# A change to a kernel

A Trainium2 kernel in raw Bass. Each change is traced through the code before it is run; then its result is given, and at the end why.

## The inputs

From the reference program:

~~~python
D_MODEL = 2048
BATCH = 1
SEQ = 256
DEPTH = 1
D_RNN = 2048
RNN_BLOCKS = 16
RNN_BLOCK_W = D_RNN // RNN_BLOCKS
CONV_W = 4
LRU_C = 8.0
HEAD_DIM = 128
HEADS_PER_GROUP = 8
DILATED_GROUPS = ((128, 1), (512, 4), (2048, 16))
N_GROUPS = len(DILATED_GROUPS)
N_ATTN_HEADS = N_GROUPS * HEADS_PER_GROUP
D_QKV = N_ATTN_HEADS * HEAD_DIM
D_ATTN_OUT = HEADS_PER_GROUP * HEAD_DIM
ATTN_BLOCK = 128
ROPE_THETA = 500000.0
ROT_DIM = HEAD_DIM // 4
NORM_EPS = 1e-6
SPLIT_SIZES = (D_RNN, D_RNN, D_QKV, D_QKV, D_QKV, D_ATTN_OUT, D_MODEL, D_MODEL)
D_IN_TOTAL = 2 * D_RNN + 3 * D_QKV + D_ATTN_OUT + 2 * D_MODEL
DEPTH_2 = 2
CHUNK = 64
Q_BLOCK = 128
EPS = 1e-6
N_BRANCH = 3
BRANCH_WIDTH = D_MODEL // 2
A_NOPE = 128
A_ROPE = 64
A_V = 128
A_HEADS = BRANCH_WIDTH // A_V
A_Q_RANK = D_MODEL // 4
A_KV_RANK = D_MODEL // 8
A_ROPE_THETA = 10000.0
B_DK = 64
B_DV = 128
B_HEADS = BRANCH_WIDTH // B_DV
B_ROT = B_DK // 4
B_ROPE_THETA = 500000.0
C_DH = 128
C_LEFT_CHUNKS = 8
def setup_inputs(seed=0):
    out = dict(first_inputs(seed))
    for name, value in second_inputs(seed + 1).items():
        if name != "x":
            out[name + "_2"] = value
    return out
def setup_inputs(seed=0):
    import zlib
    import numpy as np
    out = dict(_drawn_inputs(seed))
    spreads = {}
    factors = {'b_rg': 8.0,
     'b_ig': 8.0,
     'ln_post_g': 3.62,
     'g_pre_2': 6.128,
     'a_g_cq_2': 8.0,
     'a_g_ckv_2': 8.0,
     'a_g_q_2': 8.0,
     'a_g_k_2': 8.0,
     'b_g_q_2': 8.0,
     'b_g_k_2': 8.0,
     'b_lam_2': 3.01,
     'b_g_sub_2': 8.0,
     'c_g_q_2': 8.0,
     'c_g_k_2': 8.0,
     'c_rel_bias_2': 6.784}
    for name, (base, spread) in spreads.items():
        noise = np.random.default_rng([zlib.crc32(name.encode()), seed]).standard_normal(out[name].shape)
        drawn = base * np.exp(spread * noise) if base else spread * noise
        out[name] = jnp.asarray(drawn.astype(out[name].dtype))
    for name, factor in factors.items():
        out[name] = (out[name] * factor).astype(out[name].dtype)
    return out
~~~

## The kernel

This version passes the check below. Parts that the changes do not touch are left out, as marked.

~~~python
from contextlib import ExitStack
import numpy as np
import concourse.bass as bass
from concourse import mybir
F32 = mybir.dt.float32
F32R = mybir.dt.float32r
ALU = mybir.AluOpType
ACT = mybir.ActivationFunctionType
AX = mybir.AxisListType
P = 128
S = 256
D = 2048
NT = D // P
UC = 2048
CH = 256
NCH = D // CH
# ... lines 17 to 20 left out
RNN_X, RNN_G, QKV, D_QKV = 0, 2048, 4096, 3072
Q1, K1, V1 = QKV, QKV + D_QKV, QKV + 2 * D_QKV
Z1 = QKV + 3 * D_QKV
G_RNN, G_ATT = Z1 + 1024, Z1 + 1024 + D
D_IN1 = G_ATT + D
A_CQ, A_CKV, A_KR, A_Z = 0, 512, 768, 832
B_Q = A_Z + 1024
B_K, B_V, B_Z = B_Q + 1024, B_Q + 2048, B_Q + 3072
C_Q = B_Q + 4096
C_K, C_V, C_Z = C_Q + 1024, C_Q + 2048, C_Q + 3072
GATE = C_Q + 4096
D_IN2 = GATE + 3 * D
V_PRE, V_CW, V_CB, V_BR, V_BI, V_LAM, V_POST, N_V1 = 0, 16, 80, 96, 112, 128, 144, 160
W_PRE, W_CQ, W_CKV, W_AQN, W_AQR, W_AKN, W_AKR = 0, 16, 20, 22, 23, 24, 25
W_BQ, W_BK, W_BS, W_QC, W_KC, W_LI, W_1LI, N_V2 = 26, 27, 28, 29, 30, 31, 32, 33
ROT_HALF = {"1": 16, "B": 8}
T_C, T_S, T_R, T_M, N_TAB = 0, 256, 512, 640, 640 + 1152
T_RG = T_M + 384
def events(text):
    out = []
    for word in text.split():
        what = word.rstrip("0123456789-")
        first, _, last = word[len(what):].partition("-")
        out += [(what, j) for j in range(int(first or 0), int(last or first or 0) + 1)]
    return out
# ... lines 46 to 64 stand in the diff
SIDE = {
    "RX": {4: AGAIN, 10: FIRST | FIFTH, 11: FIRST | FIFTH, 12: FIRST},
# ... lines 67 to 74 stand in the diff
SCALE = {"1": 128 ** -0.5, "A": 192 ** -0.5, "B": 64 ** -0.5, "C": 128 ** -0.5}
UNITS = {"1": 24, "A": 6, "B": 12, "C": 12}
def units(kind):
    return UNITS[kind]
def chunk_of_unit(kind):
    if kind == "A":
        return {0: [0], 2: [1, 2], 3: [3], 5: [4]}
    return {j: [j // 2] for j in range(1, units(kind), 2)}
CHUNKS = {"1": 12, "A": 5, "B": 6, "C": 6}
U_RX, U_RG, U_GR, U_YR, U_P1 = 0, 16, 32, 48, 64
C_RX, C_RG, C_GR, C_YR, C_P1 = 0, 8, 16, 24, 32
U_YA = U_P1 + PAIRS * units("1")
C_YA = C_P1 + PAIRS * CHUNKS["1"]
U_WO, C_WO = U_YA + 8, C_YA + 8
U_L, C_L = U_WO + 16, C_WO + 8
LU = {"A": 16}
LC = {"A": 8}
LU_BR, LC_BR = {}, {}
for _k, _n in (("A", "B"), ("B", "C"), ("C", None)):
    LU_BR[_k] = LU[_k] + PAIRS * units(_k)
    LC_BR[_k] = LC[_k] + PAIRS * CHUNKS[_k]
    if _n:
        LU[_n], LC[_n] = LU_BR[_k] + 8, LC_BR[_k] + 8
LU_WO, LC_WO = LU_BR["C"] + 8, LC_BR["C"] + 8
LU_N, LC_N = LU_WO + 16, LC_WO + 8
PI = {"A": 0, "B": 1, "C": 2}
# ... lines 101 to 112 left out
    def done(self, ins):
        ins.then_inc(self.sem, 1)
        self.n += 1
        self.eng.wait_ge(self.sem, self.base + self.n)
# ... lines 117 to 124 left out
def build(nc, xT, w_in, w_gate, w_rnn, w_att, w_o, w_in2, w_uq, w_ukv, w_br, w_out2,
          vec1, vec2, blam, consts, tabs, bias_c, outT):
    ctx = ExitStack()
    with ctx:
# ... lines 129 to 134 left out
        hT = sb("hT", NT * 512, F32R)
        uT = sb("uT", NT * 512, F32R)
        xres = sb("xres", NT * S)
        with nc.sbuf_tensor("mix_r", [P, 10 * S], F32R) as mix_r:
            sq_a = [mix_r[:, 5 * S * h:5 * S * h + 5 * S].rearrange("p (t n) -> p t n", n=S) for h in range(2)]
        mix = sb("mix", NT * S)
        gat = sb("gat", NT * S)
# ... lines 142 to 148 left out
        pg = ctx.enter_context(nc.psum_tensor("pg", [P, 4 * 512], F32))
# ... lines 150 to 157 left out
        g3 = gat[:, :].rearrange("p (t n) -> p t n", n=S)
        cr = corr[:, :].rearrange("p (s t n) -> p s t n", s=2, n=S)
        pg3 = pg[:, :].rearrange("p (b n) -> p b n", n=512)
# ... lines 161 to 170 left out
        sums_of_r = {"B": u3[:, 15, P:2 * P], "C": u3[:, 15, 0:P]}
# ... lines 172 to 192 left out
        hi_done, lo_done, half_done = sem("hi_done"), sem("lo_done"), sem("half_done")
        corr_copied, evac_done = sem("corr_copied"), sem("evac_done")
        bank_done, bank_copied, bank_stored = sem("bank_done"), sem("bank_copied"), sem("bank_stored")
        act_steps, dve_steps = sem("act_steps"), sem("dve_steps")
# ... lines 197 to 223 left out
        def schedule(text):
            slots = {c: [] for c in range(2 * NCH)}
            for c, steps in enumerate(text.split("|")):
# ... lines 227 to 231 left out
        rec_dve = schedule("conv0 || conv1 | e0 ix0 | conv2 | b0 scan0 e1 ix1 | conv3 | ix2 | e2 b1 scan1 | "
                           "ix3 b2 scan2 | e3 | b3 scan3 | out0 out1 | out2 lo0 | out3 lo1 | lo2 lo3")
# ... lines 234 to 250 left out
        def transposed(kind, e):
            if kind == "1":
                return pa3[:, 0:3, 0:SM], pt_1.rearrange("p (m n) -> p m n", m=3)
            if kind == "B" or e == 0:
# ... lines 255 to 269 left out
        def _(sp):
# ... lines 271 to 319 left out
            with sp.Fori(0, PAIRS) as p:
                u = U_P1 + p * units("1")
                for part, base in enumerate((Q1, K1, V1)):
# ... lines 323 to 337 left out
            product(w_o, 0, U_WO)
            for l in range(2):
# ... lines 340 to 352 left out
                for c, col in enumerate(cols):
# ... lines 354 to 374 left out
                for kind, q0 in (("B", B_Q), ("C", C_Q)):
                    if kind == "B":
                        sp.wait_ge(u_ready, 2 * (PAIRS + 12 * l + 4))
                        sp.dma_start(tab[:, :], tabs[2]).then_inc(tab_landed, 16)
                    with sp.Fori(0, PAIRS) as p:
                        u = ul + LU[kind] + p * units(kind)
                        for part in range(4):
                            for j in range(2):
                                wide2(u + 2 * part + j, j, q0 + 1024 * part + p * CH, 1024 * j)
                            if part == 2 and kind == "C":
# ... lines 385 to 396 left out
            for c in range(NCH - 1):
                sp.wait_ge(evac_done, C_L + 2 * LC_N - NCH + c + 3)
                sp.dma_start(x_out[:, 2 * c:2 * c + 2, :], x3[:, 2 * c:2 * c + 2, :]).then_inc(out_stored, 16)
            sp.wait_ge(bank_stored, 1)
            sp.dma_start(x_out[:, NT - 2, :], x3[:, NT - 2, :]).then_inc(out_stored, 16)
            sp.wait_ge(evac_done, C_L + 2 * LC_N + 2)
            sp.dma_start(x_out[:, NT - 1, :], x3[:, NT - 1, :]).then_inc(out_stored, 16)
            sp.wait_ge(out_stored, 16 * (NCH + 1))
        @block.tensor
        def _(pe):
# ... lines 407 to 428 left out
            def feature_major(b, subs, wh, wl, op, ks, start, stop, base, side):
                return in_order(
                    ks, subs, side,
                    lambda k, s: mm(pg3[:, b + s, :], wh[k - base][:, s * P:s * P + P], op[:, k, :], start and k == ks[0], False),
                    lambda k, s: mm(pg3[:, b + s, S:], wl[k - base][:, s * P:s * P + P], op[:, k, 0:S], False,
                                    stop and k == ks[-1]))
            def token_major(b, hiw, both, op, ks, start, stop, base, side):
                return in_order(
                    ks, 2, side,
                    lambda k, s: mm(pg3[:, b + s, :], op[:, k, s * P:s * P + P], both[k - base], start and k == ks[0], False),
                    lambda k, s: mm(pg3[:, b + s, S:], op[:, k, S + s * P:S + s * P + P], hiw[k - base], False,
# ... lines 440 to 450 left out
            def opening(u0, c0, tiles_ready, first_parts, weights_parts=None, summed=None):
                for q in range(4):
                    wh, wl = split_view(q % 2, CH)
                    for h in range(2):
                        if weights_parts is None or (q, h) != (0, 0):
                            pe.wait_ge(lo_done, 2 * (u0 + q) + h + 5)
                        if q == 0:
                            pe.wait_ge(evac_done, c0 + h + 1)
                        parts = [range(4 * q, 4 * q + 2), range(4 * q + 2, 4 * q + 4)] if q or h else first_parts
                        for n, ks in enumerate(parts):
# ... lines 461 to 464 left out
                            ins = feature_major(2 * h, 2, wh, wl, u3, ks, q == 0 and n == 0, q == 3 and n == len(parts) - 1,
                                                4 * q - 4 * h, FIRST)
                        ins.then_inc(half_done, 1)
                        if summed is not None and (q, h) == (3, 0):
                            summed()
            def unit(u, j, c, cj, op, first, last, form="f", subs=2, ready=None, halves=(0, 1), first_parts=None, side=()):
                base = 0 if first else 8
                if form == "k":
                    base, first, last = 0, True, True
# ... lines 474 to 476 left out
                for h in halves:
                    pe.wait_ge(lo_done, 2 * u + h + 5)
                    if first and h == 0 and c is not None:
                        pe.wait_ge(evac_done, c + 1)
                    start, stop = first and h == 0, last and h == 1
# ... lines 482 to 484 left out
                    for n, ks in enumerate(parts):
# ... lines 486 to 494 left out
                    ins.then_inc(half_done, 1)
            def product(u0, c0, op, ready, by_bank=False):
                for j in range(2):
                    for k in range(2):
                        unit(u0 + 2 * j + k, k, c0 + j, j, op, k == 0, k == 1,
                             ready=(lambda ks: ready(ks[0] // 4)) if j == 0 else None,
                             side=FIRST | FIFTH if j == 0 else ())
# ... lines 502 to 511 left out
            def last_unit_by_bank(u, op):
                wh, wl = split_view(1, CH)
                pe.wait_ge(lo_done, 2 * u + 6)
                for s in range(2):
                    col = slice(s * P, s * P + P)
                    for k in range(8, 16):
                        mm(pg3[:, 2 + s, :], wh[k - 8][:, col], op[:, k, :], False, False)
                        ins = mm(pg3[:, 2 + s, S:], wl[k - 8][:, col], op[:, k, 0:S], False, k == 15)
                    if s == 0:
                        ins.then_inc(bank_done, 1)
                ins.then_inc(half_done, 2)
# ... lines 523 to 572 left out
            def squares_sum(kind, l):
                pe.wait_ge(ones_ready, l + 1)
                if kind == "A":
                    for h in range(2):
                        mm(pa3[:, 2, 0:S], sums_of_r["B"], sq_a[h][:, 2, :], h == 0, h == 1)
                for b in range(2):
                    for h in range(2):
                        part = sq_a[h][:, 3 * b:3 * b + 2, :].rearrange("p t n -> p (t n)") if kind == "A" else \
                            u3[:, 8 + 2 * h + b, :]
                        ins = mm(pa3[:, b, :], sums_of_r["B" if kind == "B" else "C"], part, h == 0, h == 1)
# ... lines 583 to 600 left out
            def scores(kind, e):
                blocks = [(m, tq) for m in range(MAPS[kind]) for tq in (0, 1)]
                if kind == "B":
                    blocks = [(0, 1), (1, 1), (0, 0), (1, 0)]
                for m, tq in blocks:
# ... lines 606 to 608 left out
                    else:
                        h = slice(64 * m, 64 * m + 64) if kind == "B" else slice(0, P)
# ... lines 611 to 614 left out
            def transposes(kind, e):
                sc, (out, _) = score_cols(kind, e), transposed(kind, e)
                for m in range(3 if kind == "1" else 1):
                    for b, col in enumerate((S, 0, P)):
# ... lines 619 to 635 left out
            def queries(b, u):
                wh, wl = apart_view(0, 768)
                for out, a in ((pg3[:, b, 0:S], 0), (pg3[:, b, S:], P), (pg3[:, b + 1, 0:S], 2 * P)):
# ... lines 639 to 641 left out
                ins.then_inc(half_done, 2)
            def keys_and_values(b, u):
                wh, wl = apart_view(0, 512)
                for e in range(2):
                    for k in range(2):
                        w = [x[k][:, S * e:S * e + P] for x in (wh, wl)]
                        ins = three_terms(pg3[:, b, e * S:e * S + S], *w, u3[:, 12 + k, 0:S], u3[:, 12 + k, S:], k == 0, k == 1)
                ins.then_inc(a_part, 1)
                vh, vl = ([x.rearrange("p (e n) -> p e n", e=2)[:, :, P:S] for x in w] for w in (wh, wl))
                for t in range(2):
                    for k in range(2):
                        xh, xl = (u3[:, 12 + k, a + t * P:a + t * P + P] for a in (0, S))
                        ins = three_terms(pg3[:, b + 1, t * S:t * S + S], xh, xl, vh[k], vl[k], k == 0, k == 1)
                ins.then_inc(half_done, 2)
            def pair(kind, l, p, u, c, bank=0):
# ... lines 657 to 661 left out
                for what, j in EVENTS[kind]:
                    if kind == "A" and what in "uh":
                        n, halves = (j, (0, 1)) if what == "u" else (j // 2, (j % 2,))
                        near, far = bank, 2 - bank
                        if n == 0:
                            pe.wait_ge(a_ready, l + 1)
                            pe.wait_ge(lo_done, 2 * u + 6)
                            pe.wait_ge(evac_done, c + 1)
                            queries(near, u)
                        elif n == 2:
                            pe.wait_ge(lo_done, 2 * (u + 2) + 6)
                            pe.wait_ge(evac_done, c + 3)
                            keys_and_values(near, u)
                        else:
                            cc, at = (3, far) if n < 4 else (4, near)
                            if n in (1, 4) and 0 in halves:
                                pe.wait_ge(evac_done, c + (2 if n == 1 else 5))
# ... lines 679 to 686 left out
                    elif what == "norm":
                        pe.wait_ge(sq_ready, pi - 4 + 1)
                        squares_sum(kind, l)
                    elif what == "rot":
                        pe.wait_ge(rope_gain, l + 1)
                        pe.wait_ge(evac_done, c + 3)
# ... lines 693 to 701 left out
                    elif what == "t":
                        pe.wait_ge(probs_ready, 2 * pi + j + 1)
                        if j and kind == "B":
# ... lines 705 to 715 left out
            half_product(U_YA, C_YA, 2 * PAIRS, (FIRST, FIRST))
            product(U_WO, C_WO, h3, lambda q: pe.wait_ge(mix_ready, 1 + q), by_bank=True)
            post_sum()
            for l in range(2):
# ... lines 720 to 739 left out
                for kind in "ABC":
# ... lines 741 to 744 left out
                            pair(kind, l, p, ul + LU[kind] + p * units(kind), cl_ + LC[kind] + p * CHUNKS[kind], 2 * n)
                    half_product(ul + LU_BR[kind], cl_ + LC_BR[kind], 2 * (PAIRS + 12 * l + 4 * PI[kind] + PAIRS),
                                 {"A": (FIRST, ()), "B": ((), ()), "C": (FIRST, FIRST)}[kind])
                product(ul + LU_WO, cl_ + LC_WO, h3, lambda q: pe.wait_ge(mix_ready, 4 * l + 5 + q),
                        by_bank=l == 1)
        @block.scalar
        def _(act):
            steps = Steps(act, act_steps)
            rope_keys_passed = [0]
            def hi_rope_keys(u, j, l):
                for h in range(2):
                    act.wait_ge(half_done, 2 * u + h - 3)
                    act.wait_ge(kr_landed[j][h], 32 * (l + 1))
                    nc.scalar.activation(part(j, 0, h, 0, 512), kr_raw[:, j, h, :], ACT.Copy).then_inc(hi_done, 1)
            def hi(u0, j, halves=(0, 1), n=UC // 2):
                landed = 8 * u0 + 16 * (j // 2 + 1 - rope_keys_passed[0])
                for h in halves:
                    if not (isinstance(u0, int) and u0 + j < 2):
                        act.wait_ge(half_done, 2 * (u0 + j) + h - 3)
                    act.wait_ge(raw_landed[j % 2][h], landed)
                    a = h * UC // 2
                    nc.scalar.activation(part(j, 0, h, 0, n), raw[:, bass.ds(j % 2 * UC + a, n)], ACT.Copy)\
                        .then_inc(hi_done, 1)
            def copy_corr(u_last, c, cj, n=2, skipped=0, halves=2):
                act.wait_ge(half_done, 2 * u_last + halves)
                act.wait_ge(evac_done, c + 1)
                b = 2 * (cj % 2)
                nc.scalar.activation(cr[:, cj % 2, 0:n, :], pg3[:, b:b + n, S:], ACT.Copy)\
                    .then_inc(corr_copied, 1 + skipped)
            def copy_corr_by_bank(u_last, c, n):
                act.wait_ge(bank_done, n + 1)
                act.wait_ge(evac_done, c + 1)
                nc.scalar.activation(cr[:, 1, 0, :], pg3[:, 2, S:], ACT.Copy).then_inc(bank_copied, 1)
                act.wait_ge(half_done, 2 * u_last + 2)
                nc.scalar.activation(cr[:, 1, 1, :], pg3[:, 3, S:], ACT.Copy).then_inc(corr_copied, 1)
            def product(u0, c0, gates=None):
                with act.Fori(0, NCH // 2) as i:
                    if gates is not None:
                        gate_sigmoid(i, c0, gates)
                    for j in range(2):
                        hi(u0 + 4 * i, 2 * j + 2)
                        copy_corr(u0 + 4 * i + 2 * j + 1, c0 + 2 * i + j, j)
                        hi(u0 + 4 * i, 2 * j + 3)
            def half_product(u0, c0, g0, last):
                gate_sigmoid(0, c0, g3)
                for i in range(NCH // 2):
                    for j in range(2):
                        copy_corr(u0 + 2 * i + j, c0 + 2 * i + j, j)
                        hi(u0 + 2 * i, j + 2)
                        if j == 0 and i < NCH // 2 - 1:
                            gate_sigmoid(i + 1, c0, g3)
                    if last:
                        act.wait_ge(merged, g0 + 2 * i + 2)
                        nc.scalar.activation(h3[:, bass.ds(4 * i, 4), 0:S], m3[:, bass.ds(4 * i, 4), :], ACT.Copy)\
                            .then_inc(mix_hi, 1)
            def exp_table():
                act.preload_act_table_set("natural_log_exp_and_others")
            def rsqrt(out, mean, scale, sem_=None):
                steps.done(nc.scalar.activation(out, mean, ACT.Ln, bias=eps, scale=scale))
# ... lines 804 to 821 left out
            def gate_sigmoid(i, c0, gates):
                act.wait_ge(evac_done, c0 + 2)
                gt = gates[:, bass.ds(4 * i, 4), :]
                nc.scalar.activation(gt, gt, ACT.Sigmoid).then_inc(g_sig, 1)
            def recurrence(step, q):
                r, i, _, mq = rec(q)
                if step == "tap":
                    xc = rec(q)[2]
                    act.wait_ge(evac_done, C_RG + 2)
# ... lines 831 to 865 left out
                elif step == "gs":
                    act.wait_ge(evac_done, C_RG + 2 * q + 2 + 2)
                    act.wait_ge(rc_scan, q // 2 + 2)
                    nc.scalar.activation(rec_gate[q], g3[:, quarters[q], :], ACT.Sigmoid).then_inc(rc_gs, 1)
# ... lines 870 to 887 left out
            for n, tiles in enumerate(RX_TILES):
                act.wait_ge(x_landed[n - 1] if n else x_first, 16)
                gained(u3, x3, v1[:, V_PRE:V_PRE + NT], tiles).then_inc(hp_hi, 1)
# ... lines 891 to 899 left out
                if n:
                    squares(g3, n - 1)
            opening_end(U_RX, C_RX, 0)
            for c in range(2, NCH):
# ... lines 904 to 906 left out
                if c in (2, 3, 4):
                    split_h(0, g3, {2: (0,), 3: (1, 2), 4: (3,)}[c])
# ... lines 909 to 920 left out
            def exponentials(kind, e, hd):
                nmax, lsum, _ = head_stats(kind, e)
                act.wait_ge(max_ready, hd + 1)
                for n, part in enumerate(softmax_parts(kind, e)):
# ... lines 925 to 930 left out
            def z_sigmoid(z, zt, evacuated, times=1):
                act.preload_act_table(ACT.Sigmoid)
                act.wait_ge(evac_done, evacuated)
                nc.scalar.activation(zt, z, ACT.Sigmoid).then_inc(z_sig, times)
                exp_table()
            def pair(kind, l, p, u, c, bank=0):
                pi = pi_of(kind, l, p)
                ends = chunk_of_unit(kind)
                for what, j in ACT_EVENTS[kind]:
# ... lines 940 to 945 left out
                    elif what == "q":
                        act.wait_ge(evac_done, c + 3 + j)
# ... lines 948 to 951 left out
                    elif what in "uh":
# ... lines 953 to 956 left out
                        if kind in "BC" and j == 3 and what == "u":
                            hi(u, 5, (0,))
                            act.wait_ge(evac_done, c + 2 + 2)
# ... lines 960 to 968 left out
                    elif what == "norm":
# ... lines 970 to 972 left out
                        rsqrt(nt3[:, 5:9, :], pa[:, 0:1024].rearrange("p (t n) -> p t n", n=S),
                              1.0 / (64 if kind == "B" else P), r_ready)
                    elif what == "s":
                        exponentials(kind, j, hd)
                    elif what == "t":
                        act.wait_ge(tr_done, hd + 1)
                        if j and kind in "1B":
                            act.wait_ge(pv_done, 2 * pi + 1)
                        src, dst = transposed(kind, j)
                        nc.scalar.activation(dst, src, ACT.Copy).then_inc(pt_ready, 1)
                    elif what == "p" and kind == "B":
                        act.wait_ge(pv_done, hd + 1)
                        nc.scalar.activation(nt3[:, 2 + 2 * j, :], weighted(kind, j), ACT.Square).then_inc(osq_ready, 1)
                    elif what == "p":
                        split_o(kind, p, j, hd)
                    elif what == "n":
                        act.wait_ge(on_done, n_of(l, p) + j + 1)
                        rsqrt(nt3[:, 3 + 2 * j, :], pa3[:, j, 0:S], 1.0 / P, or_ready)
                    elif what == "o":
                        split_o(kind, p, j, hd)
            with act.Fori(0, PAIRS) as p:
                pair("1", 0, p, U_P1 + p * units("1"), C_P1 + p * CHUNKS["1"])
            act.preload_act_table(ACT.Sigmoid)
            half_product(U_YA, C_YA, G_YA, True)
            exp_table()
            post = v1[:, V_POST:V_POST + NT]
            for c in range(NCH):
                hi(U_WO + 2 * c, 2)
                if c < NCH - 1:
                    copy_corr(U_WO + 2 * c + 1, C_WO + c, c)
                    hi(U_WO + 2 * c, 3)
                    act.wait_ge(evac_done, C_WO + c + 3)
                    gained(m3, g3, post, tiles_of(c)).then_inc(y_scaled, 1)
            copy_corr_by_bank(U_WO + 2 * NCH - 1, C_WO + NCH - 1, 0)
            hi(U_L, 1, (0,))
            norm_scale(1)
            act.wait_ge(evac_done, C_WO + NCH + 2)
            gained(m3, g3, post, tiles_of(NCH - 1)).then_inc(y_scaled, 1)
            act.wait_ge(vec_landed, 32)
            pre = v2[:, W_PRE:W_PRE + NT]
            for n, tiles in enumerate(FIRST_TILES):
                act.wait_ge(x_ready, n + 1)
                gained(u3, x3, pre, tiles).then_inc(hp_hi, 1)
                if n == 2:
                    hi(U_L, 1, (1,))
                if n > 1:
                    squares(m3, n - 2)
            for l in range(2):
                ul, cl_ = U_L + l * LU_N, C_L + l * LC_N
                for c in range(8):
                    for j in range(2):
                        if c == 2:
                            hi_rope_keys(ul + 6 + j, j, l)
                        else:
                            hi(ul, 2 * c + j + 2)
                        if j == 0:
                            if c == 1 - l:
                                norm_scale(2 + l)
                            copy_corr(ul + 2 * c + 1, cl_ + c, c, 1 if c == 3 else 2)
                    if c == 2:
                        rope_keys_passed[0] += 1
                    if c in (1, 2):
                        split_h(1 + l, g3, (2 * c - 2, 2 * c - 1))
                    if c == 3:
                        act.wait_ge(lam_prod, l + 1)
                        nc.scalar.activation(lam2, lam2, ACT.Exp).then_inc(lam_exp, 1)
                        act.wait_ge(evac_done, cl_ + 4 + 2)
                        nc.scalar.activation(m3[:, 6:12, :], m3[:, 0:6, :], ACT.Square)
                        nc.scalar.activation(m3[:, 12, :], kr, ACT.Square).then_inc(a_sq, 1)
                    if c == 5:
                        act.wait_ge(a_sum, l + 1)
                        rsqrt(nt3[:, 0, :], pa3[:, 0, 0:S], 1.0 / 512)
                        rsqrt(nt3[:, 1, :], pa3[:, 0, S:], 1.0 / 256)
                        rsqrt(nt3[:, 2, :], pa3[:, 1, 0:S], 1.0 / 64, a_rs)
                        act.wait_ge(a_val, l + 1)
                        nc.scalar.activation(u3[:, 8:14, 0:S], m3[:, 6:12, :], ACT.Copy).then_inc(a_hi, 1)
                        nc.scalar.activation(u3[:, 15, 0:S], cst[:, P:3 * P], ACT.Copy).then_inc(ones_ready, 1)
                z_sigmoid(z3[:, 0:8, :], g3[:, 8:16, :], cl_ + LC["A"] + 2, PAIRS)
                for kind in "ABC":
                    turns = 2 if kind == "A" else 1
                    with act.Fori(0, PAIRS // turns) as i:
                        mark = steps.loop(i, ACT_PAIR_STEPS[kind] * turns)
                        for n in range(turns):
                            p = i * turns + n
                            pair(kind, l, p, ul + LU[kind] + p * units(kind), cl_ + LC[kind] + p * CHUNKS[kind], 2 * n)
                    steps.end(mark, PAIRS // turns)
                    act.preload_act_table(ACT.Sigmoid)
                    half_product(ul + LU_BR[kind], cl_ + LC_BR[kind], G_L + l * G_N + NCH * PI[kind], kind == "C")
                    exp_table()
                uo, co = ul + LU_WO, cl_ + LC_WO
                if l == 0:
                    act.wait_ge(vec_landed, 48)
                for c in range(NCH):
                    if l == 0 or c < NCH - 1:
                        hi(uo + 2 * c, 2)
                    if l == 1 and c == NCH - 1:
                        copy_corr_by_bank(uo + 2 * c + 1, co + c, 1)
                    else:
                        copy_corr(uo + 2 * c + 1, co + c, c)
                    if l == 0 or c < NCH - 1:
                        hi(uo + 2 * c, 3)
                    if l == 0:
                        act.wait_ge(evac_done, co + c + 3)
                        gained(u3, x3, v2[:, W_PRE:W_PRE + NT], tiles_of(c)).then_inc(hp_hi, 1)
        @block.vector
        def _(dve):
            steps = Steps(dve, dve_steps)
            tt, stt = nc.vector.tensor_tensor, nc.vector.scalar_tensor_tensor
            def lo_rope_keys(u, j):
                for h in range(2):
                    dve.wait_ge(hi_done, 2 * u + h + 1)
                    tt(part(j, 1, h, 0, 512), kr_raw[:, j, h, :], part(j, 0, h, 0, 512).bitcast(F32),
                       ALU.subtract).then_inc(lo_done, 1)
            def lo(u0, j, halves=(0, 1), n=UC // 2):
                for h in halves:
                    dve.wait_ge(hi_done, 2 * (u0 + j) + h + 1)
                    a = h * UC // 2
                    tt(part(j, 1, h, 0, n), raw[:, bass.ds(j % 2 * UC + a, n)], part(j, 0, h, 0, n).bitcast(F32),
                       ALU.subtract).then_inc(lo_done, 1)
            def join(c, cj, out, n=2):
# ... lines 1093 to 1101 stand in the diff
            def store(c, cj, out, n=2):
                join(c, cj, out, n).then_inc(evac_done, 1)
            def product(u0, c0, dest):
                with dve.Fori(0, NCH // 2) as i:
                    for j in range(2):
                        lo(u0 + 4 * i, 2 * j + 2)
                        store(c0 + 2 * i + j, j, dest[:, bass.ds(4 * i + 2 * j, 2), :])
                        lo(u0 + 4 * i, 2 * j + 3)
            def gated(i, j, c0, gates, gate, first):
                c, tiles, t = c0 + 2 * i + j, bass.ds(4 * i + 2 * j, 2), sums_of(j)
                store(c, j, t)
                dve.wait_ge(evac_done, c + 3)
                if j == 0:
                    dve.wait_ge(g_sig, 4 * gates + i + 1)
                gt, mt = gate[:, tiles, :], m3[:, tiles, :]
                if first:
                    tt(mt, t, gt, ALU.mult).then_inc(merged, 1)
                else:
                    steps.done(tt(t, t, gt, ALU.mult))
                    tt(mt, mt, t, ALU.add).then_inc(merged, 1)
            def gated_half_product(u0, c0, gates, first):
                with dve.Fori(0, NCH // 2) as i:
                    mark = steps.loop(i, 0 if first else 2)
                    for j in range(2):
                        gated(i, j, c0, gates, g3, first)
                        lo(u0 + 2 * i, j + 2)
                steps.end(mark, NCH // 2)
            def mixed_half_product(u0, c0, gates, splits):
# ... lines 1130 to 1133 left out
                for i in range(NCH // 2):
                    for j in range(2):
                        gated(i, j, c0, gates, g3, False)
# ... lines 1137 to 1140 left out
            def chunk_squares(c, x):
                dve.wait_ge(evac_done, c + 3)
# ... lines 1143 to 1145 left out
            def add_squares(n):
                dve.wait_ge(n_sum, n)
                tt(sq_sum, sq_sum, sq_new, ALU.add).then_inc(n_sum, 1)
# ... lines 1149 to 1162 left out
            def sum_quarter(k, sq, q):
                dve.wait_ge(n_sq, 4 * k + q + 1)
                steps.done(tt(sq[:, quarters[0], :], sq[:, quarters[0], :], sq[:, quarters[q], :], ALU.add))
            def sum_rest(sq):
                steps.done(tt(sq_new, sq[:, 0:2, :], sq[:, 2:4, :], ALU.add))
                tt(sq_new[:, 0, :], sq_new[:, 0, :], sq_new[:, 1, :], ALU.add).then_inc(n_sum, 1)
# ... lines 1169 to 1175 left out
            def sum_squares(k, sq, u):
# ... lines 1177 to 1179 left out
                steps.done(tt(sq_new, sq[:, 0:2, :], sq[:, 2:4, :], ALU.add))
                tt(sq_new[:, 0, :], sq_new[:, 0, :], sq_new[:, 1, :], ALU.add).then_inc(n_sum, 1)
                lo(u, 3, (1,))
                lo(u, 4)
            def scaled_store(c, cj, out, n=2):
                steps.done(join(c, cj, out, n))
                tt(out, out, over(scale, n), ALU.mult).then_inc(evac_done, 1)
            def over(table, n):
                return table.unsqueeze(1).broadcast_to([table.shape[0], n, S])
            def decay():
# ... lines 1190 to 1194 left out
                steps.done(nc.vector.tensor_scalar(s, y, 2.0, None, ALU.add))
# ... lines 1196 to 1198 left out
                steps.done(nc.vector.tensor_scalar(q, s2, 1.0 / 17, 1.0 / 15, ALU.mult, ALU.add))
                for k in (13, 11, 9, 7, 5, 3, 1):
                    steps.done(tt(q, q, s2, ALU.mult))
                    steps.done(nc.vector.tensor_scalar(q, q, 1.0 / k, None, ALU.add))
                steps.done(tt(q, q, s, ALU.mult))
                steps.done(nc.vector.tensor_scalar(sp_t[0], sp_t[0], 0.0, None, ALU.max))
                steps.done(stt(q, q, 2.0, sp_t[0], ALU.mult, ALU.add))
                nc.vector.tensor_scalar(cl, q, -LRU_C, None, ALU.mult)
                nc.vector.tensor_scalar(ncl, q, LRU_C, None, ALU.mult).then_inc(sp_done, 1)
            def convolution(q):
                _, _, xc, mq = rec(q)
                dve.wait_ge(rc_tap, q + 1)
                for back in (1, 2, 3):
                    for k in range(4):
                        w = V_CW + 16 * (3 - back) + 4 * q + k
                        ins = stt(xc[:, k, back:S], mq[:, k, 0:S - back], v1[:, w:w + 1], xc[:, k, back:S],
                                  ALU.mult, ALU.add)
# ... lines 1216 to 1218 left out
            def recurrence(step, q):
# ... lines 1220 to 1222 left out
                elif step == "e":
                    dve.wait_ge(rc_a2, q + 1)
                    stt(mq, rec_a2, 1.0, mq, ALU.add, ALU.mult).then_inc(rc_e, 1)
# ... lines 1226 to 1232 left out
                elif step == "scan":
                    for k in range(4):
                        ins = nc.vector.tensor_tensor_scan(mq[:, k, :], r[:, k, :], i[:, k, :], 0.0, ALU.mult, ALU.add)
                    ins.then_inc(rc_scan, 1)
                elif step == "out":
                    gq = g3[:, quarters[q], :]
# ... lines 1239 to 1247 left out
            nc.vector.memset(lam2, 0.0).then_inc(evac_done, 2)
            nc.vector.memset(lam, 0.0)
            dve.wait_ge(vec_landed, 16)
            pre1 = v1[:, V_PRE:V_PRE + NT]
            for n, tiles in enumerate(RX_TILES):
# ... lines 1253 to 1261 left out
                else:
                    lo(U_RX, n - 1)
                    sum_quarter(0, g3, n - 1)
            sum_rest(g3)
            opening_end(U_RX, C_RX, 1, m3)
            for q in range(2):
                normed_tiles(g3, pre1, q)
            for c in range(2, NCH):
# ... lines 1270 to 1276 left out
                if c == 2:
                    for q in range(2, 4):
                        normed_tiles(g3, pre1, q)
                if c in (2, 3, 4):
                    for q in {2: (0,), 3: (1, 2), 4: (3,)}[c]:
                        h_lo(0, g3, q)
                if c == 6:
                    decay()
            for c in range(2 * NCH):
# ... lines 1286 to 1290 left out
                dest, t = (g3 if c < NCH else x3), 2 * (c % NCH)
# ... lines 1292 to 1300 left out
            def rotate(x, partner, tmp, n, semaphore):
# ... lines 1302 to 1304 left out
                tt(x, x, tmp, ALU.add).then_inc(semaphore, 1)
# ... lines 1306 to 1311 left out
            def maxima(kind, e, hd):
# ... lines 1313 to 1315 left out
                if e and kind in "1B":
                    dve.wait_ge(tr_done, hd)
                m0 = T_M + (SM * e if kind == "C" else 0)
                steps.done(stt(sc.rearrange("p (m n) -> p m n", m=nm), pa3[:, bank:bank + nm, 0:SM], SCALE[kind],
                               tab[:, m0:m0 + SM * nm].rearrange("p (m n) -> p m n", m=nm), ALU.mult, ALU.add))
                nmax, _, _ = head_stats(kind, e)
                for n, part in enumerate(softmax_parts(kind, e)):
# ... lines 1323 to 1325 left out
            def probabilities(kind, e, hd):
# ... lines 1327 to 1331 left out
                if kind == "B":
# ... lines 1333 to 1338 left out
                else:
                    for n, part in enumerate(parts):
                        ins = nc.vector.tensor_scalar(part, part, rsum[:, n:n + 1], None, ALU.mult)
                ins.then_inc(probs_ready, 1)
            def target(kind, p, cc):
                if kind == "1":
# ... lines 1345 to 1350 left out
                    return g3[:, bass.ds(4 * p + 2 * (cc - 10), 2), :]
                if kind == "A":
                    return g3[:, bass.ds(4 * p + 2 * (cc - 3), 2), :]
# ... lines 1354 to 1356 left out
                return g3[:, bass.ds(4 * p + 2 * (cc - 4), 2), :]
# ... lines 1358 to 1364 left out
            def pair(kind, l, p, u, c, bank=0):
                pi = pi_of(kind, l, p)
                ends = chunk_of_unit(kind)
                for what, j in DVE_EVENTS[kind]:
                    hd = 2 * pi + j
                    if kind == "A" and what in "uh":
                        n, halves = (j, (0, 1)) if what == "u" else (j // 2, (j % 2,))
                        both = [pg3[:, b, :].rearrange("p (t n) -> p t n", n=S) for b in (bank, bank + 1)]
                        if n == 0:
                            dve.wait_ge(half_done, 2 * u + 2)
                            nc.vector.tensor_copy(qk_l[:, 0:2, :], both[0])
                            nc.vector.tensor_copy(qk_l[:, 2:3, :], both[1][:, 0:1, :]).then_inc(evac_done, 1)
                        elif n == 2:
                            dve.wait_ge(a_part, 4 * l + p + 1)
                            nc.vector.tensor_copy(qk_l[:, 3:5, :], both[0]).then_inc(evac_done, 1)
                            dve.wait_ge(half_done, 2 * (u + 2) + 2)
                            nc.vector.tensor_copy(v_l, both[1]).then_inc(evac_done, 1)
                            squares_lo(4 * l + p, 1).then_inc(sq_ready, 1)
                            gate_z(z3[:, bass.ds(2 * p, 2), :], g3[:, bass.ds(2 * p + 8, 2), :], PAIRS + 12 * l + PAIRS)
# ... lines 1384 to 1403 left out
                    elif what == "norm":
                        gq, gk = {"A": (W_AQN, W_AKN), "B": (W_BQ, W_BK), "C": (W_QC, W_KC)}[kind]
# ... lines 1406 to 1412 left out
                        if kind == "B":
# ... lines 1414 to 1416 left out
                    elif what == "rot":
                        if kind == "1":
                            dve.wait_ge(tab_landed, 16)
                            dve.wait_ge(evac_done, c + 2 + j + 1)
                            rotate_near(kind, qk_1[0:32, 2 * j:2 * j + 2, :], nt3[0:32, 0:2, :], 2)
                        elif kind == "A":
# ... lines 1423 to 1426 left out
                            steps.done(tt(q, q, turned, ALU.add))
# ... lines 1428 to 1430 left out
                    elif what == "s":
                        if kind == "C":
# ... lines 1433 to 1436 left out
                    elif (what == "p" and kind != "B") or what == "n":
                        z = z3[:, bass.ds(2 * p + j, 1), :] if kind == "A" else z3[:, j:j + 1, :]
                        o = (o_1 if kind == "1" else o_l)[j]
                        if kind == "B":
# ... lines 1441 to 1446 left out
                        ins.then_inc(o_ready, 1)
                    elif what == "lo":
                        dve.wait_ge(o_hi, hd + 1)
                        ut, o = u3[:, bass.ds(2 * p + j, 1), :], (o_1 if kind == "1" else o_l)[j].unsqueeze(1)
                        tt(ut[:, :, S:], o, ut[:, :, 0:S].bitcast(F32), ALU.subtract).then_inc(u_ready, 1)
            PAIR_STEPS = {"1": 17, "A": 7, "B": 14, "C": 5}
            def pairs(kind, l, u0, c0):
                turns = 2 if kind == "A" else 1
                with dve.Fori(0, PAIRS // turns) as i:
                    mark = steps.loop(i, PAIR_STEPS[kind] * turns)
                    for n in range(turns):
                        p = i * turns + n
                        pair(kind, l, p, u0 + p * units(kind), c0 + p * CHUNKS[kind], 2 * n)
                steps.end(mark, PAIRS // turns)
            pairs("1", 0, U_P1, C_P1)
            mixed_half_product(U_YA, C_YA, 1, 0)
            pre = v2[:, W_PRE:W_PRE + NT]
            clear_sums()
            for c in range(NCH):
                lo(U_WO + 2 * c, 2)
                y = g3[:, 2 * c:2 * c + 2, :]
                if c < NCH - 1:
                    store(C_WO + c, c, y)
                    steps.done(chunk_squares(C_WO + c, y))
                    add_squares(PRE_SUMS[0] + 1 + c)
# ... lines 1472 to 1478 stand in the diff
            tt(sq_new[:, 1, :], g3[:, NT - 1, :], g3[:, NT - 1, :], ALU.mult).then_inc(n_last, 1)
            lo(U_L, 1, (0,))
            dve.wait_ge(x_landed[0], 32)
            dve.wait_ge(vec_landed, 32)
            dve.wait_ge(y_scaled, NCH - 1)
            dve.wait_ge(n_rs, 2)
            def times_factor(n):
                k = slice(FIRST_TILES[n][0], FIRST_TILES[n][-1] + 1)
                steps.done(tt(m3[:, k, :], m3[:, k, :], over(scale, len(FIRST_TILES[n])), ALU.mult))
            def new_x(n):
                k = slice(FIRST_TILES[n][0], FIRST_TILES[n][-1] + 1)
                tt(x3[:, k, :], x3[:, k, :], m3[:, k, :], ALU.add).then_inc(x_ready, 1)
            def first_split(n):
                gained_lo(pre, FIRST_TILES[n], RAW_BASE[1] + 1 + n)
            times_factor(0)
            new_x(0)
            times_factor(1)
            first_split(0)
            new_x(1)
            times_factor(2)
            new_x(2)
            first_split(1)
            first_split(2)
            for n in range(3, len(FIRST_TILES)):
                if n == len(FIRST_TILES) - 1:
# ... lines 1504 to 1510 left out
            def lambda_sums(l):
# ... lines 1512 to 1515 left out
                nc.vector.tensor_reduce(lam2, prod, AX.X, ALU.add).then_inc(lam_prod, 1)
            def lambda_value(l):
                dve.wait_ge(lam_exp, l + 1)
                steps.done(tt(lam, lam2[:, 0:1], lam2[:, 1:2], ALU.subtract))
                steps.done(tt(lam, lam, v2[:, W_LI:W_LI + 1], ALU.add))
            for l in range(2):
                ul, cl_ = U_L + l * LU_N, C_L + l * LC_N
                for c in range(8):
# ... lines 1524 to 1543 left out
                    if c in (0, 1):
                        for q in (2 * c, 2 * c + 1):
                            normed_tiles(g3, pre, q)
                    if 1 <= c <= 4:
                        h_lo(1 + l, g3, c - 1)
                    if c == 2:
                        lambda_sums(l)
                    elif c == 4:
# ... lines 1552 to 1556 left out
                        tt(m3[:, 10, :], m3[:, 10, :], m3[:, 11, :], ALU.add)
                        steps.done(tt(m3[:, 6:8, :], m3[:, 6:8, :], m3[:, 8:10, :], ALU.add))
                        tt(m3[:, 6, :], m3[:, 6, :], m3[:, 7, :], ALU.add).then_inc(a_summed, 1)
                    if c == 5:
                        dve.wait_ge(a_rs, l + 1)
                        for t in range(6):
                            g = W_CQ + t
                            stt(m3[:, 6 + t, :], m3[:, t, :], v2[:, g:g + 1], nt3[:, t // 4, :], ALU.mult, ALU.mult)
                        stt(kr, kr, v2[:, W_AKR:W_AKR + 1], nt3[:, 2, :], ALU.mult, ALU.mult).then_inc(a_val, 1)
                        dve.wait_ge(a_hi, l + 1)
                        tt(u3[:, 8:14, S:], m3[:, 6:12, :], u3[:, 8:14, 0:S].bitcast(F32), ALU.subtract)\
                            .then_inc(a_ready, 1)
                dve.wait_ge(a_rot, l + 1)
                rotate(kr.unsqueeze(1), pa3[:, 2:3, 0:S], nt3[:, 3:4, :], 1, kr_ready)
                for kind in "ABC":
                    pairs(kind, l, ul + LU[kind], cl_ + LC[kind])
                    gates, half = 2 + 3 * l + PI[kind], (ul + LU_BR[kind], cl_ + LC_BR[kind])
                    if kind == "C":
                        mixed_half_product(*half, gates, 4 + 4 * l)
                    else:
                        gated_half_product(*half, gates, kind == "A")
                uo, co = ul + LU_WO, cl_ + LC_WO
                if l == 0:
                    clear_sums()
                    dve.wait_ge(vec_landed, 48)
                for c in range(NCH):
                    last = c == NCH - 1
                    if l == 0 or not last:
                        lo(uo + 2 * c, 2)
                    if l == 0 and c:
# ... lines 1587 to 1595 stand in the diff
                    tt(xt, xt, t, ALU.add).then_inc(evac_done, 1)
                    if l == 0 and last:
                        lo(uo + 2 * c, 3)
                        gained_lo(pre, PAIR_TILES[c], RAW_BASE[2] + 1 + c)
                    if l == 0:
                        steps.done(chunk_squares(co + c, xt))
                        add_squares(PRE_SUMS[1] + 1 + c)
                    if not last:
                        lo(uo + 2 * c, 3)
                if l == 0:
                    dve.wait_ge(n_sum, PRE_SUMS[2] - 1)
                    tt(sq_new[:, 0, :], sq_sum[:, 0, :], sq_sum[:, 1, :], ALU.add).then_inc(n_sum, 1)
ACT_PAIR_STEPS = {"A": 4, "B": 4, "C": 2}
def tables():
    pos = np.arange(S, dtype=np.float32)
    q = np.arange(S)[:, None]
    k = np.arange(S)[None, :]
    out = np.zeros((3, P, N_TAB), np.float32)
    def rope(n, first, half, inv):
        ang = pos[:, None] * inv[None, :].astype(np.float32)
        cos, sin = np.cos(ang).T, np.sin(ang).T
        out[n, :, T_C:T_C + S] = np.where(out[n, :, T_C:T_C + S] == 0, 1, out[n, :, T_C:T_C + S])
        for a, sign, other in ((first, -1.0, first + half), (first + half, 1.0, first)):
            out[n, a:a + half, T_C:T_C + S] = cos
            out[n, a:a + half, T_S:T_S + S] = sign * sin
            for i in range(half):
# ... lines 1622 to 1632 left out
    for n, ms in enumerate((groups, [chunked], [chunked, chunked])):
# ... lines 1634 to 1684 left out
~~~

## The check

Each version is built for the chip and then run in the instruction-level simulator with its race detector on. The run must end, and the outputs must be finite and agree with the reference within bounds. A version can fail by a data race, a semaphore race, a deadlock, NaN or inf, wrong values, a read of memory that it has not written, or a refusal by the build. The simulator fills memory that was never written with NaN and refuses most reads of bytes that still belong to an earlier tile.

## Change 1, to the kernel above

~~~diff
--- before.py
+++ after.py
@@ -46,19 +46,19 @@
 EVENTS = {
     "1": events("u12-15 s0 u16-17 t0 u18 s1 u19-20 p0 t1 u21 p1 u22-23"),
     "A": events("u0-2 h6 rot norm h7-8 s h9-10 t0-1 h11 p0-1"),
-    "B": events("u0-4 norm u5-6 s0 u7-8 t0 s1 u9 p0 h20 t1 h21 p1 h22 n0-1 h23"),
-    "C": events("u0-4 norm u5-6 s0-1 u7-8 t0-1 u9 p0 u10 p1 u11"),
+    "B": events("u0-4 norm u5-6 s0 u7-8 t0 s1 u9 p0 t1 h20-21 p1 h22 n0-1 h23"),
+    "C": events("u0-4 norm u5-6 s0-1 u7-8 t0-1 u9-10 p0-1 u11"),
 }
 ACT_EVENTS = EVENTS | {
     "1": events("u0-11") + EVENTS["1"],
     "A": events("u0 q0 u1 q1 u2 h6 norm h7-8 s0-1 h9-10 t0-1 h11 p0-1"),
-    "B": events("u0-4 norm u5-6 s0 u7-8 t0 s1 u9 p0 h20 t1 h21 p1 h22 n0-1 h23 o0-1"),
+    "B": events("u0-4 norm u5-6 s0 u7-8 t0 s1 u9 p0 t1 h20-21 p1 h22 n0-1 h23 o0-1"),
 }
 DVE_EVENTS = {
     "1": events("u0-2 rot0 u3-4 rot1 u5-6 rot2 u7-8 rot3 u9-10 rot4 u11-12 rot5 u13-15 s0 x0 u16-18 s1 x1 u19-20 p0 u21 lo0 p1 u22 lo1 u23"),
     "A": events("u0 q0 u1-2 h6 rot norm h7-8 s0-1 x0-1 h9-11 p0-1 lo0-1"),
     "B": events("u0-4 norm rot u5-6 s0 x0 u7-8 s1 x1 u9 h20-22 n0-1 h23 lo0-1"),
-    "C": events("u0-4 norm u5-6 s0-1 x0-1 u7-9 p0 u10 lo0 p1 lo1 u11"),
+    "C": events("u0-4 norm u5-6 s0-1 x0-1 u7-10 p0-1 lo0-1 u11"),
 }
 RUNS = -1
 FIRST, FIFTH, AGAIN = frozenset((0,)), frozenset((4,)), frozenset((RUNS, 4))
@@ -67,8 +67,8 @@
     "RG": {4: FIRST, 8: FIRST, 12: FIRST, 16: FIRST, 22: AGAIN, 24: AGAIN},
     "1": {16: FIRST, 18: FIRST, 19: FIRST, 21: FIRST, 22: FIRST},
     "A": {1: FIRST, 3: FIRST | FIFTH, 4: FIFTH, 5: FIFTH},
-    "B": {5: FIRST, 7: FIRST, 9: FIRST, 10: FIRST | FIFTH, 11: FIRST | FIFTH},
-    "C": {5: FIRST, 7: FIRST, 9: FIRST, 10: FIRST, 11: FIRST},
+    "B": {5: FIRST, 7: FIRST, 9: FIRST, 10: FIRST, 11: FIRST | FIFTH},
+    "C": {5: FIRST, 7: FIRST, 9: FIRST, 11: FIRST},
     "head": [{0: FIRST, 3: FIRST, 8: AGAIN, 12: FIRST, 14: FIRST}, {1: FIFTH, 2: AGAIN, 8: AGAIN, 12: FIRST, 14: FIRST}],
 }
 MAPS = {"1": 3, "A": 1, "B": 2, "C": 1}
@@ -1093,9 +1093,9 @@
                 dve.wait_ge(corr_copied, c + 1)
                 b = 2 * (cj % 2)
                 return tt(out, pg3[:, b:b + n, 0:S], cr[:, cj % 2, 0:n, :], ALU.add)
-            def join_bank(c, s, out, n=0):
+            def join_bank(c, s, out):
                 if s == 0:
-                    dve.wait_ge(bank_copied, n + 1)
+                    dve.wait_ge(bank_copied, 1)
                 else:
                     dve.wait_ge(corr_copied, c + 1)
                 return tt(out, pg3[:, 2 + s, 0:S], cr[:, 1, s, :], ALU.add)
@@ -1472,7 +1472,7 @@
                     lo(U_WO + 2 * c, 3)
             last = C_WO + NCH - 1
             dve.wait_ge(n_sum, PRE_SUMS[0] + NCH)
-            steps.done(join_bank(last, 0, g3[:, NT - 2, :], 0))
+            steps.done(join_bank(last, 0, g3[:, NT - 2, :]))
             tt(sq_new[:, 0, :], g3[:, NT - 2, :], g3[:, NT - 2, :], ALU.mult).then_inc(n_last, 1)
             join_bank(last, 1, g3[:, NT - 1, :]).then_inc(evac_done, 1)
             dve.wait_ge(evac_done, last + 3)
@@ -1587,9 +1587,13 @@
                         gained_lo(pre, PAIR_TILES[c - 1], RAW_BASE[2] + c)
                     t, xt = cr[:, c % 2, :, :], x3[:, 2 * c:2 * c + 2, :]
                     if l == 1 and last:
-                        steps.done(join_bank(co + c, 0, t[:, 0, :], 1))
+                        dve.wait_ge(bank_done, 2)
+                        steps.done(tt(xt[:, 0, :], pg3[:, 2, 0:S], xt[:, 0, :], ALU.add))
+                        dve.wait_ge(bank_copied, 2)
                         tt(xt[:, 0, :], xt[:, 0, :], t[:, 0, :], ALU.add).then_inc(bank_stored, 1)
-                        steps.done(join_bank(co + c, 1, t[:, 1, :]))
+                        dve.wait_ge(half_done, 2 * (uo + 2 * c + 1) + 2)
+                        steps.done(tt(xt[:, 1, :], pg3[:, 3, 0:S], xt[:, 1, :], ALU.add))
+                        dve.wait_ge(corr_copied, co + c + 1)
                         tt(xt[:, 1, :], xt[:, 1, :], t[:, 1, :], ALU.add).then_inc(evac_done, 1)
                         continue
                     steps.done(join(co + c, c, t))
~~~

### Trace

1. The hunks in order.
- EVENTS/ACT_EVENTS "B": `p0 h20 t1 h21` becomes `p0 t1 h20-21`; event order on TensorE and ScalarE around `t1` (`probs_ready`, `tr_done`, `pv_done`, `half_done`, `hi_done`).
- EVENTS "C" (also used by ScalarE): `u9 p0 u10 p1` becomes `u9-10 p0-1`.
- DVE_EVENTS "C": `u7-9 p0 u10 lo0 p1 lo1` becomes `u7-10 p0-1 lo0-1` (`o_ready`, `o_hi`, `u_ready`).
- SIDE: "B" unit 10 loses FIFTH; "C" unit 10 loses its entry.
- `join_bank` loses `n`; for s == 0 it waits `bank_copied >= 1`.
- The first-layer call drops its argument 0.
- Last chunk for l == 1: two `join_bank` calls give way to direct VectorE reads of `pg3[:, 2, 0:S]` and `pg3[:, 3, 0:S]` into `xt`, with waits on `bank_done`, `bank_copied`, `half_done`, `corr_copied`.

2. `join_bank` and its first-layer call. The call passed n = 0, so the wait was `bank_copied >= 1` and stays 1. ScalarE's `copy_corr_by_bank(..., 0)` makes the first increment. No remaining caller needs 2. Nothing moves here.

3. Geometry of the last chunk. `pg` is `[P, 4 * 512]` float32, and `pg3` views it as 4 rows of 512 floats, 2 KiB each. The Trainium skill, "PSUM — Partial Sum Buffer", gives a bank as 2 KiB per partition, so `pg3[:, 2, :]` is one bank-sized row. With S = 256, `0:S` and `S:` are the two halves of that same row. For l = 1, c = NCH − 1 = 7: `t = cr[:, 1, :, :]`, `xt = x3[:, 14:16, :]`.

4. Increments of `bank_done`. `last_unit_by_bank` holds `if s == 0: ins.then_inc(bank_done, 1)`. It runs under `by_bank=True` for `U_WO` (value 1) and under `by_bank=l == 1` (value 2). The increment to 2 sits on the last matmul into `pg3[:, 2, S:]`. Then the s = 1 matmuls fill bank row 3 and the last one does `then_inc(half_done, 2)`.

5. ScalarE on bank row 2, with n = 1: `act.wait_ge(bank_done, n + 1)` is a wait for 2; `act.wait_ge(evac_done, c + 1)` is a wait for co + 8; then `activation(cr[:, 1, 0, :], pg3[:, 2, S:], ACT.Copy).then_inc(bank_copied, 1)`. The count of `evac_done`: the printed waits `evac_done >= co + c + 3` after chunk c show that chunk c's store brings it to co + c + 3. So co + 8 is reached after chunk 5, well before the last unit ends. ScalarE's start is thus released by `bank_done` reaching 2.

6. VectorE on bank row 2, before and after. Before: `join_bank(co + c, 0, t[:, 0, :], 1)` waited `bank_copied >= 2`, so its read of `pg3[:, 2, 0:S]` followed the completion of ScalarE's read. After: `dve.wait_ge(bank_done, 2)` and at once `tt(xt[:, 0, :], pg3[:, 2, 0:S], xt[:, 0, :], ALU.add)`. The wait `bank_copied >= 2` now comes after this instruction. Does anything else order the two reads? VectorE's earlier waits: chunk 6's `join` waits `corr_copied >= co + 7`, which ScalarE raises in chunk 6's `copy_corr`, before `copy_corr_by_bank`. For c = 7 `lo(uo + 2 * c, 2)` is skipped, so chunk 7 adds no `hi_done` wait. In the other direction ScalarE waits only for `evac_done >= co + 8`, raised two chunks earlier. Both engines are released by the same increment and read the same bank on all 128 partitions, with no edge either way.

7. Is read beside read a fault? The Trainium skill, "PSUM — Partial Sum Buffer", states that any two of TensorE, ScalarE and VectorE on one bank and quadrant raise a collision error, a ScalarE read with a VectorE read included, and whether or not the columns are disjoint; colliding readers mostly get wrong data. It says to guard by bank and quadrant, not by address. The halves `0:S` and `S:` differ in address only. This is an unordered PSUM bank conflict.

8. Bank row 3. ScalarE: `act.wait_ge(half_done, 2 * u_last + 2)` with u_last = uo + 15, then it reads `pg3[:, 3, S:]` and raises `corr_copied` to co + 8. VectorE: `dve.wait_ge(half_done, 2 * (uo + 2 * c + 1) + 2)`, the same value 2·(uo + 15) + 2, then it reads `pg3[:, 3, 0:S]`. VectorE has seen `bank_copied >= 2`, which covers only ScalarE's first copy. The wait `corr_copied >= co + 8` follows the read. A second conflict of the same kind stands on this row.

9. The other properties of the new block. Against TensorE: row 2 is read after `bank_done` 2, while the matmuls go to row 3; row 3 is read after the final `half_done`. Both are closed by those waits. Each `tt` has at most one PSUM input and an SBUF float32 output, legal for VectorE. The sum becomes (hi + x) + corr in place of x + (hi + corr), a rounding difference only. The count of `steps.done` calls stays two, and each one orders the write of `xt` before the next add. `t[:, 0, :]` is read after `bank_copied >= 2` and `t[:, 1, :]` after `corr_copied >= co + 8`, both written by the ScalarE copies. `bank_stored` and `evac_done` keep one increment each, so the output DMAs' waits hold.

10. Order for "B". TensorE and ScalarE both move `t1` ahead of `h20`. TensorE's `t1` waits `probs_ready >= 2 * pi + 2`, raised at VectorE's `x1`, which precedes `u9` in the unchanged DVE list. `x1` needs ScalarE's `s1`, which precedes `u9`. ScalarE's `t1` waits `tr_done` and `pv_done >= 2 * pi + 1`, from TensorE's `t1` and `p0`, both ahead of `h20`. The weight split runs two units ahead (`hi(u0, 2 * j + 2)`, `lo_done >= 2 * u + h + 5`), so TensorE's `h20` does not appear to need ScalarE's `h20`. No cycle shows in the printed waits. The PSUM targets of `p0` and the extra wait under `if j and kind == "B"` are left out.

11. Order for "C". All three engines now run unit 10 before `p0`. ScalarE's `p0`, `p1` call `split_o`, after VectorE's `o_ready`; VectorE's `p0-1` precede `lo0-1`, which wait `o_hi >= hd + 1`. The chain TensorE p, VectorE p, ScalarE split, VectorE lo runs forward. `o_l[j]` is indexed per head, so `p1` ahead of `lo0` writes another buffer. The `weighted` targets for the two heads are left out.

12. SIDE. The body of `in_order` is left out, so the effect of FIRST and FIFTH cannot be traced from the printed lines. The entries removed match the places where `t1` and `p0` no longer interrupt unit 10.

13. Weighing. The reorderings show no cycle or lost wait in the printed lines. The unordered reads of rows 2 and 3 of `pg` by ScalarE and VectorE exist on every schedule, since no semaphore links them, and they come at the end of layer l = 1. The open point is whether the detector counts a read against a read in one bank; the check lists PSUM bank conflicts, and the passing code ordered exactly this pair. The expected first failure is a bank conflict on `pg3[:, 2, :]`, reported as a data race.

Verdict before the run: it fails with a data race (chance of passing: 17 in 100).

### Result

The version failed with a data race.

~~~text
PsumBankConflict: PSUM bank conflict (core 0): Activation READ(pg) and the earlier DVE READ(pg) both use PSUM bank 2, partitions 0-31, and nothing orders them: the earlier instruction is DVE instruction #2706 and engine Activation is only synchronized with DVE instructions through #2705.
Prior Instruction I-21482 : DVE TensorTensor wait:S[bank_done]>=2 out=[dt.float32@xres_set+3584:[[4096, 128], [1, 256]]] in=[dt.float32@pg_set+1024:[[2048, 128], [1, 256]], dt.float32@xres_set+3584:[[4096, 128], [1, 256]]] op=AluOpType.add  update:S[dve_steps]++1
Current Instruction I-16812 : ACT Activation wait:S[evac_done]>=312 out=[dt.float32@corr_set+512:[[1024, 128], [1, 256]]] in=[dt.float32@pg_set+1280:[[2048, 128], [1, 256]], 0, 1, 0] func=ActivationFunctionType.Copy  update:S[bank_copied]++1
~~~

## Trying a fix

Steps 6 and 7 found this fault: DVE #2706 holds `bank_done >= 2`, ACT I-16812 holds `evac_done >= 312`, and both read bank 2. Step 8 names the bank 3 twin. Each correction wait must precede its direct read; delaying ScalarE instead would need a new edge.

~~~diff
--- before.py
+++ after.py
@@ -1588,11 +1588,9 @@
                     t, xt = cr[:, c % 2, :, :], x3[:, 2 * c:2 * c + 2, :]
                     if l == 1 and last:
-                        dve.wait_ge(bank_done, 2)
+                        dve.wait_ge(bank_copied, 2)
                         steps.done(tt(xt[:, 0, :], pg3[:, 2, 0:S], xt[:, 0, :], ALU.add))
-                        dve.wait_ge(bank_copied, 2)
                         tt(xt[:, 0, :], xt[:, 0, :], t[:, 0, :], ALU.add).then_inc(bank_stored, 1)
-                        dve.wait_ge(half_done, 2 * (uo + 2 * c + 1) + 2)
+                        dve.wait_ge(corr_copied, co + c + 1)
                         steps.done(tt(xt[:, 1, :], pg3[:, 3, 0:S], xt[:, 1, :], ALU.add))
-                        dve.wait_ge(corr_copied, co + c + 1)
                         tt(xt[:, 1, :], xt[:, 1, :], t[:, 1, :], ALU.add).then_inc(evac_done, 1)
                         continue
~~~

`bank_copied >= 2` and `corr_copied >= co + 8` follow ScalarE's reads, which themselves follow `bank_done` and the final `half_done`, so TensorE's writes are covered too. The direct adds into `xt`, the two counted steps and all increments stay. No cycle arises, since ScalarE's copies need nothing from this block. The conflict stood in the last chunk of l = 1, so the reordered pairs had probably run already; a hidden fault or a rounding miss is a small risk. Chance of passing: 93 in 100.

The patched version passed the check.

The pass confirms the two moved waits together: each direct add now follows ScalarE's copy from its bank, so the patch cures both conflicts (not run on a chip). It gives up the overlap of those adds with the copies; the direct adds into `xt` remain. No run tested the bank 3 hunk alone.

## Why change 1 failed

The rule comes from the Trainium skill, "PSUM — Partial Sum Buffer": two engines on one bank and quadrant at once collide, read against read and disjoint columns included. In the passing kernel `join_bank` waited for ScalarE's copy before reading the bank, which protected both rows. On a chip an overlap raises the collision error and can return wrong data (not run).

The trace in hindsight. Step 6 decided it, and step 7 supplied the rule. One clause of step 13 is false: the printed check does not list PSUM bank conflicts by name. It lists data races, and the run reported this conflict as one. The result settles step 13's doubt: the detector counts a read against a read in one bank. The second conflict of step 8, on bank 3, is not reported; the patched version orders that pair too. Steps 10 to 12 rested on left-out lines (`in_order`, the targets of `p0`, `weighted`); the patched version keeps those reorderings, so they clear the simulator check.

To carry over. When a change moves an engine's read or write of PSUM ahead of a wait, list every other engine that reads or writes the same 2 KiB bank and quadrant, disjoint columns included, and find the semaphore that orders the two; a shared wait on the matmul's increment orders neither reader against the other.
